# A change to a kernel

A Trainium2 kernel in raw Bass. Each change is traced through the code before it is run; then its result is given, and at the end why.

## The inputs

From the reference program:

~~~python
D_MODEL = 1024
BATCH = 1
SEQ = 1024
DEPTH = 2
DEC_BATCH = 8
DEC_SEQ = 8
PAST_LEN = 2048
PAGE_SIZE = 128
N_EVEN = (DEPTH + 1) // 2
N_ODD = DEPTH // 2
HALF_W = D_MODEL // 2
H_A = 4
DV_A = HALF_W // H_A
DK_A = DV_A // 2
RET_CHUNK = 128
RET_THETA = 10000.0
G_B = 4
DG_B = HALF_W // G_B
MLP_CHUNK = 128
H_C = 4
DK_C = 128
DV_C = HALF_W // H_C
HGRN_CHUNK = 64
HD_D = 64
HQ_D = HALF_W // HD_D
HKV_D = 2
WINDOW = 128
ROPE_THETA = 500000.0
ROT_DIM_D = HD_D // 4
N_MEM = 256
H_X = 4
HD_X = 128
D_FF = ((8 * D_MODEL // 3 + 255) // 256) * 256
CONV_W = 3
EPS = 1e-6
EVEN_SIZES = (H_A * DK_A, H_A * DK_A, H_A * DV_A, H_A * DV_A, G_B * DG_B, G_B * DG_B)
ODD_SIZES = (H_C * DK_C, H_C * DK_C, H_C * DV_C, H_C * DV_C, HQ_D * HD_D, HKV_D * HD_D, HKV_D * HD_D)
EVEN_OUT = H_A * DV_A + G_B * DG_B
ODD_OUT = H_C * DV_C + HQ_D * HD_D
kernel_name = 'hybrid_retention_gmlp_hgrn2_swa_step'
F32 = jnp.float32
~~~

The reference program's inputs, by name, type and shape:

~~~text
x_prompt: float32 [1, 1024, 1024]
x_sample: float32 [8, 8, 1024]
state_ret: float32 [1, 8, 4, 64, 128]
state_hgrn: float32 [1, 8, 4, 128, 128]
cache_swa_k: float32 [1, 8, 128, 2, 64]
cache_swa_v: float32 [1, 8, 128, 2, 64]
cache_mem_k: float32 [2, 8, 256, 4, 128]
cache_mem_v: float32 [2, 8, 256, 4, 128]
state_ffn_conv: float32 [2, 8, 2, 2816]
mem_prompt: float32 [1, 256, 1024]
norm_mix_g: float32 [2, 1024]
norm_mem_g: float32 [2, 1024]
norm_ffn_g: float32 [2, 1024]
ev_w_in: float32 [1, 1024, 2560]
ev_w_out: float32 [1, 1024, 1024]
ret_gn_g: float32 [1, 4, 128]
mlp_norm_g: float32 [1, 4, 128]
mlp_w_s: float32 [1, 4, 128, 128]
mlp_b_s: float32 [1, 4, 128]
od_w_in: float32 [1, 1024, 2816]
od_w_out: float32 [1, 1024, 1024]
hgrn_lb_logits: float32 [2, 512]
hgrn_onorm_g: float32 [1, 4, 128]
swa_qnorm_g: float32 [1, 64]
swa_knorm_g: float32 [1, 64]
swa_sinks: float32 [1, 8]
mem_w_q: float32 [2, 1024, 512]
mem_w_kv: float32 [2, 1024, 1024]
mem_qnorm_g: float32 [2, 128]
mem_knorm_g: float32 [2, 128]
mem_w_o: float32 [2, 512, 1024]
ffn_w_gate: float32 [2, 1024, 2816]
ffn_w_up: float32 [2, 1024, 2816]
ffn_conv_w: float32 [2, 3, 2816]
ffn_conv_b: float32 [2, 2816]
ffn_w_down: float32 [2, 2816, 1024]
~~~

## The kernel

This version passes the check below. Parts that the changes do not touch are left out, as marked.

~~~python
from contextlib import ExitStack
import numpy as np
import concourse.bass as bass
from concourse import mybir
F32 = mybir.dt.float32
F32R = mybir.dt.float32r
ALU = mybir.AluOpType
ACT = mybir.ActivationFunctionType
AX = mybir.AxisListType
STOP = 999
DUMP = False
P = 128
D = 1024
KT = D // P
SEQ, NB, NS = 1024, 8, 8
S = NB * NS
T = SEQ + S
NBLK = SEQ // P
HEADS = 4
# ... lines 20 to 22 left out
MEM = 256
# ... lines 24 to 27 left out
TOK = [(j * P, P) for j in range(NBLK)] + [(SEQ, S)]
LEVELS = 7
FIRST = 16
class Count:
    def __init__(self, sem):
        self.sem, self.base = sem, 0
    def at(self, n):
        return n + self.base
    def adds(self, n):
        self.base += n
class Chain:
    def __init__(self, sem):
        self.sem, self.n, self.term = sem, 0, None
# ... lines 41 to 46 left out
        self.term, self.start, self.per = i * per, self.n, per
    def leave(self, rounds):
# ... lines 49 to 57 stand in the diff
class Lead:
    def __init__(self, srcs, gain=None, inv=None, spill=False, reload=None, arriving=None):
        self.srcs, self.gain, self.inv, self.spill, self.reload, self.arriving = srcs, gain, inv, spill, reload, arriving
# ... lines 61 to 65 left out
def _build(nc, io, ctx):
# ... lines 67 to 84 left out
    X, _ = place("residual", KT * T)
    Hf, at = place("work_h", 2 * KT * T)
    HHf, _ = place("moving_hi", KT * T, F32R, at)
    HLf, _ = place("moving_lo", KT * T, F32R, at + KT * T)
    Rf, at = place("work_r", 13 * T)
    HIDH, _ = place("hidden_hi", PART * T, F32R, at)
    HIDL, _ = place("hidden_lo", PART * T, F32R, at + PART * T)
    Wf, at = place("work_w", 6 * D)
    WRAW = [place(f"w_raw{s}", D, F32, at + s * D)[0] for s in range(2)]
    WHI = [place(f"w_hi{s}", D, F32R, at + (2 + s) * D)[0] for s in range(2)]
    WLO = [place(f"w_lo{s}", D, F32R, at + (4 + s) * D)[0] for s in range(2)]
    CST, _ = place("constants", 4 * T + 1408)
    COS, SIN, SPARE, MASK = CST[:, 0:T], CST[:, T:2 * T], tiled(CST[:, 2 * T:4 * T]), CST[:, 4 * T:4 * T + 1408]
    IDENT, ROT, ONES, ONES128, ONES64 = (place(n, P)[0] for n in ("ident", "rot", "ones1024", "ones128", "ones64"))
    GAIN, _ = place("gains", 3 * KT)
    COL, _ = place("columns", 64)
    SM, _ = place("small", 80)
    EPSC, _ = place("eps", 1)
    ONE, _ = place("one", 1)
    CENTER, _ = place("center", P)
    ctx.enter_context(nc.sbuf_tensor("slab", [P, slab[0]], F32))
    X, H, R = tiled(X), tiled(Hf), tiled(Rf)
    HH, HL, HIDH, HIDL = tiled(HHf), tiled(HLf), tiled(HIDH), tiled(HIDL)
    OT = X
# ... lines 109 to 111 left out
    def view(flat, at, *dims):
        n = 1
        for d in dims:
            n *= d
        v = flat[:, at:at + n]
        if len(dims) == 2:
            v = v.rearrange("p (a b) -> p a b", b=dims[1])
        if len(dims) == 3:
            v = v.rearrange("p (a b c) -> p a b c", b=dims[1], c=dims[2])
        return v
    act_own, dve_own, pool_own = Chain(sem("act_own")), Chain(sem("dve_own")), Chain(sem("pool_own"))
    w_loaded = [count(f"w_loaded{s}") for s in range(2)]
    w_split = count("w_split")
    prefetched = [0]
    ahead = [False]
# ... lines 127 to 132 left out
    def load(pairs, zero=()):
# ... lines 134 to 136 left out
            def _(pool):
                for z in zero:
                    nc.gpsimd.memset(z, 0.0).then_inc(cleared.sem, 1)
            @block.sync
            def _(sp):
                if zero:
                    sp.wait_ge(cleared.sem, cleared.at(len(zero)))
                for dst, src in pairs:
                    sp.dma_start(dst, src).then_inc(loaded.sem, 16)
                sp.wait_ge(loaded.sem, loaded.at(16 * len(pairs)))
        loaded.adds(16 * len(pairs))
        cleared.adds(len(zero))
    def slot(buf, kt):
        return buf[:, 0:kt * P].rearrange("p (k n) -> p k n", n=P)
    def chunk(w, kt, c):
        return w.rearrange("(k p) n -> p k n", p=P)[:, :, bass.ds(c * P, P)]
    def rounds(eng, chunks, body, start=0, chain=None, per=0):
# ... lines 154 to 169 left out
    def load_weights(sp, pick, chunks, then, o=0, all_split=False):
        def body(c, s, i):
            sp.wait_ge(w_split.sem, w_split.at(c + (o - 1)))
            src, kt = pick(c, s, i)
            sp.dma_start(slot(WRAW[s], kt), src).then_inc(w_loaded[s].sem, 16)
        rounds(sp, chunks, body, start=1 if prefetched[0] else 0)
        prefetched[0] = 0
        if then:
            pick2, n2 = then
            for c in range(min(2, n2)):
                sp.wait_ge(w_split.sem, w_split.at(o + (chunks if all_split else last_user(c, chunks) + 1)))
                src, kt = pick2(c, c, 0)
                sp.dma_start(slot(WRAW[c], kt), src).then_inc(w_loaded[c].sem, 16)
            prefetched[0] = min(2, n2)
    def halve(eng, s, kt):
        raw, hi, lo = (b[s][:, 0:kt * P] for b in (WRAW, WHI, WLO))
        if eng is nc.gpsimd:
            own = pool_own
            nc.gpsimd.tensor_tensor(hi, raw, ONE.to_broadcast([P, kt * P]), ALU.mult).then_inc(own.sem, 1)
        else:
            own = dve_own
# ... lines 191 to 203 stand in the diff
            pool.wait_ge(w_loaded[0].sem, w_loaded[0].at(8 * o + 16 * ((chunks + 1) // 2) + 16))
            pool.wait_ge(tile_full.sem, tile_full.at(o + last_user(0, chunks) + 1))
            halve(nc.gpsimd, 0, then[0](0, 0, 0)[1])
# ... lines 207 to 212 left out
    def columns(w, kt, n=None):
# ... lines 214 to 219 left out
    squared, square_used, summed, rooted = count("squared"), count("square_used"), count("summed"), count("rooted")
    hi_made, lo_made = count("hi_made"), count("lo_made")
    arrived = [count(f"x_arrived{q}") for q in range(KT // 2)]
    SQ, ACC = [R[:, 9, :], R[:, 10, :]], R[:, 11, :]
    def lead_scalar(act, lead):
        for t, x in enumerate(lead.srcs):
            if lead.arriving and t % 2 == 0:
                act.wait_ge(arrived[t // 2].sem, 16)
            act.activation(HH[:, t, :], x, ACT.Copy, scale=1.0 if lead.gain is None else GAIN[:, lead.gain + t:lead.gain + t + 1]).then_inc(hi_made.sem, 1)
        if lead.inv is not None:
            for k, x in enumerate(lead.srcs):
                if k >= 2:
                    act.wait_ge(square_used.sem, square_used.at(k - 1))
                act.activation(SQ[k % 2], x, ACT.Square).then_inc(squared.sem, 1)
            act.wait_ge(summed.sem, summed.at(1))
            act.activation(lead.inv[:, 0:1024].rearrange("p (a b) -> p a b", b=512), PS[:, 6:8, :], ACT.Sqrt, bias=EPSC[:, 0:1])
            act.activation(lead.inv[:, 1024:T], PS[:, 2, 448:512], ACT.Sqrt, bias=EPSC[:, 0:1]).then_inc(rooted.sem, 1)
    def lead_vector(dve, lead):
        for t, x in enumerate(lead.srcs):
            dve.wait_ge(hi_made.sem, hi_made.at(t + 1))
            if lead.gain is None:
                last = dve.tensor_tensor(HL[:, t, :], x, HH[:, t, :].bitcast(F32), ALU.subtract)
            else:
# ... lines 243 to 254 stand in the diff
        if lead.spill:
# ... lines 256 to 261 stand in the diff
        if lead.reload is not None:
            reloaded.adds(16 * KT)
# ... lines 264 to 270 stand in the diff
            if lead and lead.spill:
                store(sp, io["yT"].rearrange("(k p) t -> p k t", p=P), X[:, :, :])
            if lead and lead.reload is not None:
# ... lines 274 to 279 left out
            for dst, src in loads:
                sp.dma_start(dst, src).then_inc(loaded.sem, 16)
            load_weights(sp, pick, chunks, then, all_split=split_on == "vector")
            if loads:
                sp.wait_ge(loaded.sem, loaded.at(16 * len(loads)))
# ... lines 285 to 292 stand in the diff
            pe.wait_ge(w_split.sem, w_split.at(c + (o + 1)))
            pe.wait_ge(tile_free.sem, tile_free.at(c + (o - 1)))
        def body(c, s, i, norm=False):
            hi, lo = slot(WHI[s], kt), slot(WLO[s], kt)
            ready(c)
            for n, (a, m) in enumerate(spans):
                if norm and n == 2:
                    pe.wait_ge(square_used.sem, square_used.at(KT))
# ... lines 301 to 321 left out
                    turn(c - 1)
            turn(chunks - 1)
# ... lines 324 to 330 stand in the diff
        again = chunks if to.rows is not None or to.rotate else to.norm[2] if to.norm else 0
        ranges = [(0, 512), (512, 512), (1024, 64)]
        def tile(c):
# ... lines 334 to 341 stand in the diff
                    if c >= again:
                        return
                    if in_place or to.norm:
                        pe.wait_ge(activated.sem, activated.at(c + 1))
                    else:
                        pe.wait_ge(tile_free.sem, tile_free.at(c + 1))
                    for q, (toks, j) in enumerate(groups):
                        n = 3 * c + q
                        b, w = ranges[q]
                        if n >= 2:
                            pe.wait_ge(taken.sem, taken.at(n - 1))
# ... lines 353 to 365 left out
                def _(dve):
                    split_weights(nc.vector, kt, chunks, skip)
            elif lead or to.times is not None or to.residual:
                @block.vector
                def _(dve):
# ... lines 371 to 383 left out
                    def norm(c):
# ... lines 385 to 391 left out
                    def rotate_tile(c):
# ... lines 393 to 395 left out
                        for q, (b, w) in enumerate(ranges):
                            n = 3 * c + q
                            dve.wait_ge(turned.sem, turned.at(n + 1))
                            dve.tensor_tensor(partner[:, b:b + w], PS[:, 6 + n % 2, 0:w], sin[:, b:b + w], ALU.mult).then_inc(taken.sem, 1)
                        dve.tensor_tensor(whole(c), whole(c), cos, ALU.mult).then_inc(dve_own.sem, 1)
                        dve.wait_ge(taken.sem, taken.at(3 * c + 3))
                        dve.wait_ge(dve_own.sem, dve_own.next())
                        dve.tensor_tensor(whole(c), whole(c), partner, ALU.add).then_inc(dve_own.sem, 1)
# ... lines 404 to 417 left out
            def _(act):
                def body(c, s, i):
                    if to.times is None:
                        act.wait_ge(tile_full.sem, tile_full.at(c + 1))
                        for ps, a, m, rows in pieces(3 * s, spans):
                            last = act.activation(cut(to.buf, tile(c), a, m, rows), ps, to.func or ACT.Copy)
                        last.then_inc(tile_free.sem, 1)
                    elif to.func:
# ... lines 426 to 432 stand in the diff
                        return
                    for q, (toks, j) in enumerate(groups):
                        n = 3 * c + q
                        b, w = ranges[q]
                        if to.norm and q == 0 and c:
                            act.wait_ge(normed.sem, normed.at(c))
                        act.wait_ge(turned.sem, turned.at(n + 1))
                        if to.norm:
                            act.activation(to.norm[4][:, b:b + w], PS[:, 6 + n % 2, 0:w], ACT.Sqrt, bias=EPSC[:, 0:1]).then_inc(taken.sem, 1)
                        else:
                            m = toks[0][1]
                            ps = PS[0:m, 6 + n % 2, 0:len(toks) * P].rearrange("p (j n) -> p j n", n=P)
                            act.activation(to.rows[0:m, j:j + len(toks), c * P:(c + 1) * P], ps, ACT.Copy).then_inc(taken.sem, 1)
                def square(c):
# ... lines 447 to 451 left out
                    act.activation(to.norm[3], whole(c), ACT.Square).then_inc(activated.sem, 1)
# ... lines 453 to 465 left out
                elif not to.residual and (to.times is None or to.func):
                    rounds(act, chunks, body)
        counted(chunks)
        loaded.adds(16 * len(loads))
        if lead:
# ... lines 471 to 478 stand in the diff
        turned = count("turned_rows")
        with nc.Block() as block:
            @block.tensor
            def _(pe):
                for b, (srcs, dsts) in enumerate(pairs):
                    for x, v in enumerate(srcs):
                        m = v.shape[1]
                        last = pe.transpose(PS[0:m, b, x * P:(x + 1) * P], v, IDENT[:, :])
                    last.then_inc(turned.sem, 1)
            @block.scalar
            def _(act):
                for b, (srcs, dsts) in enumerate(pairs):
                    act.wait_ge(turned.sem, turned.at(b + 1))
                    m = srcs[0].shape[1]
                    ps = PS[0:m, b, 0:len(srcs) * P].rearrange("p (j n) -> p j n", n=P)
                    for dst, c in dsts:
                        act.activation(dst, ps[:, :, c], ACT.Copy)
# ... lines 496 to 500 left out
    def cut(buf, tile, a, m, rows):
        v = buf[:, bass.ds(tile, 1), a:a + m].rearrange("p a b -> p (a b)")
        return v.rearrange("p (r b) -> p r b", r=rows) if rows > 1 else v
# ... lines 504 to 510 stand in the diff
        n_t, n_p = len(srcs), len(pieces(0, spans))
        def sums(t):
            return 3 if center else 3 * (t % 2)
        with nc.Block() as block:
            @block.tensor
            def _(pe):
# ... lines 517 to 525 left out
                for t in range(n_t):
                    if center and t + 1 < n_t:
                        take_mean(t + 1)
                    pe.wait_ge(squared.sem, squared.at(t + 1))
# ... lines 530 to 537 left out
            def _(act):
                def square(t):
# ... lines 540 to 547 left out
                    act.activation(scratch[t % 2], srcs[t], ACT.Square).then_inc(squared.sem, 1)
                square(0)
                for t in range(n_t):
# ... lines 551 to 555 left out
                    for ps, a, m, rows in pieces(sums(t), spans):
                        act.activation(shaped(scratch[2 + t % 2], a, m, rows), ps, ACT.Sqrt, bias=EPSC[:, 0:1]).then_inc(rooted.sem, 1)
            @block.vector
            def _(dve):
                if center:
                    dve.tensor_tensor(CENTER, IDENT, ones, ALU.subtract).then_inc(turned.sem, 1)
                for t in range(n_t):
                    dve.wait_ge(rooted.sem, rooted.at(n_p * (t + 1)))
                    inv = scratch[2 + t % 2]
# ... lines 565 to 570 stand in the diff
                    for t in range(n_t):
                        pool.wait_ge(scaled.sem, scaled.at(t + 1))
                        nc.gpsimd.tensor_tensor(dsts[t], srcs[t], times[t], ALU.mult)
            if loads:
                @block.sync
                def _(sp):
                    for dst, src in loads:
                        sp.dma_start(dst, src).then_inc(loaded.sem, 16)
                    sp.wait_ge(loaded.sem, loaded.at(16 * len(loads)))
# ... lines 580 to 586 left out
    def rotate(tiles, scratch):
        rotated, taken, cosined, added = count("rotated"), count("rotated_taken"), count("rotated_cos"), count("rotated_added")
        with nc.Block() as block:
            @block.tensor
            def _(pe):
                for t, x in enumerate(tiles):
                    if t >= 2:
                        pe.wait_ge(taken.sem, taken.at(t - 1))
                    for n, (a, m) in enumerate(SPANS):
                        last = pe.matmul(PS[:, 3 * (t % 2) + n, 0:m], ROT[:, :], x[:, a:a + m], start=True, stop=True)
                    last.then_inc(rotated.sem, 1)
            @block.gpsimd
            def _(pool):
                for t, x in enumerate(tiles):
                    pool.wait_ge(rotated.sem, rotated.at(t + 1))
                    nc.gpsimd.tensor_tensor(x, x, COS[:, :], ALU.mult).then_inc(cosined.sem, 1)
            @block.vector
            def _(dve):
                for t, x in enumerate(tiles):
# ... lines 606 to 610 left out
                    last.then_inc(taken.sem, 1)
                    dve.wait_ge(cosined.sem, cosined.at(t + 1))
                    dve.wait_ge(taken.sem, taken.at(t + 1))
                    dve.tensor_tensor(x, x, scratch[t % 2], ALU.add).then_inc(added.sem, 1)
# ... lines 615 to 619 left out
    with nc.Block() as block:
        consts = [(IDENT[:, :], io["ident"]), (GAIN[:, :], io["gain0"])]
        @block.sync
        def _(sp):
            for dst, src in consts:
                sp.dma_start(dst, src).then_inc(loaded.sem, 16)
            for c in range(2):
                sp.dma_start(slot(WRAW[c], KT), chunk(io["ev_w_in"][:, 512:1024], KT, c)).then_inc(w_loaded[c].sem, 16)
            prefetched[0] = 2
            sp.wait_ge(loaded.sem, loaded.at(16 * len(consts)))
        @block.gpsimd
# ... lines 631 to 644 stand in the diff
    loaded.adds(16 * 2)
    env = Shared()
    env.COL = COL
    env.COS = COS
    env.CST = CST
    env.EPSC = EPSC
    env.GAIN = GAIN
    env.H = H
    env.HH = HH
    env.HHf = HHf
    env.HIDH = HIDH
    env.HIDL = HIDL
    env.HL = HL
    env.HLf = HLf
    env.Hf = Hf
    env.IDENT = IDENT
    env.MASK = MASK
    env.ONES128 = ONES128
    env.ONES64 = ONES64
    env.OT = OT
    env.ONE = ONE
    env.OTf = OTf
    env.PS = PS
    env.PSf = PSf
    env.R = R
    env.ROT = ROT
    env.Rf = Rf
    env.SIN = SIN
    env.SM = SM
    env.SPARE = SPARE
    env.WHI = WHI
    env.WLO = WLO
    env.WRAW = WRAW
    env.Wf = Wf
    env.X = X
    env.act_own = act_own
    env.chunk = chunk
    env.count = count
    env.cut = cut
    env.dve_own = dve_own
    env.load = load
    env.loaded = loaded
    env.pieces = pieces
    env.pool_own = pool_own
    env.project = project
    env.rotate = rotate
    env.slot = slot
    env.store = store
    env.stored = stored
    env.stores = stores
    env.tile_norm = tile_norm
    env.view = view
    env.ahead = ahead
    env.load_weights = load_weights
    env.split_weights = split_weights
    env.split_ahead = split_ahead
    env.lo_made = lo_made
    env.rounds = rounds
# ... lines 703 to 708 stand in the diff
    env.turn_rows = turn_rows
    env.tile_full = tile_full
    env.tile_free = tile_free
    n_stage = [0]
    def run(f, *a, **k):
        n_stage[0] += 1
        if STOP < 999 and n_stage[0] <= STOP:
            print(n_stage[0], f.__name__, end=" ")
        if n_stage[0] <= STOP:
            f(*a, **k)
# ... lines 719 to 724 left out
def _layer0(nc, io, env, run):
    g = env
    X, H, OT, R, Rf, Hf, OTf, PS, PSf, view, count, P_ = g.X, g.H, g.OT, g.R, g.Rf, g.Hf, g.OTf, g.PS, g.PSf, g.view, g.count, P
    MASK, COS, SIN, COL, SM, IDENT = g.MASK, g.COS, g.SIN, g.COL, g.SM, g.IDENT
    act_own, dve_own = g.act_own, g.dve_own
    HHL = (g.HH, g.HL)
# ... lines 731 to 735 left out
    SAMPLE_STATE = view(Hf, 4 * T, NB, 2, 256)
# ... lines 737 to 740 left out
    INV = g.SPARE[:, 1, :]
    ws = [g.columns(w_in[:, 512 * i:512 * (i + 1)], KT, 4) for i in range(5)]
    out = g.columns(io["ev_w_out"], KT, 8)
    run(g.project, ws[1][0], HHL, KT, 4, To(OT, times=INV, rows=VA), then=ws[4], lead=Lead([X[:, k, :] for k in range(KT)], gain=0, inv=INV, arriving=True), loads=tables)
    run(g.project, ws[4][0], HHL, KT, 4, To(OT, func=ACT.Gelu, times=INV, rows=VB), then=ws[0])
    centered, squared, var, rooted, rows = (count(n) for n in ("gate_centered", "gate_squared", "gate_var", "gate_rooted", "gate_rows"))
    V3 = VB.rearrange("p n (g d) -> p (n g) d", d=P)
    V_SQ = [(view(OTf, 4 * T, 32, P), slice(0, 32)), (view(g.CST, 0, 4, P), slice(32, 36))]
    mean, inv = SM[:, 0:36], SM[:, 36:72]
# ... lines 750 to 773 left out
        act.activation(inv, inv, ACT.Sqrt, scale=1.0 / P, bias=g.EPSC[:, 0:1]).then_inc(rooted.sem, 1)
    run(g.project, ws[0][0], HHL, KT, 4, To(R, 0, times=INV, rotate=(g.ROT, COS, SIN, OT[:, 0, :])), then=ws[2])
    run(g.project, ws[2][0], HHL, KT, 4, To(OT, 0, func=ACT.Silu, times=INV), then=ws[3], meanwhile=Meanwhile([center_rows, scale_rows, gain_rows], root_rows))
    for c in (centered, squared, var, rooted, rows):
        c.adds(1)
    run(g.project, ws[3][0], HHL, KT, 4, To(OT, 4, func=ACT.Gelu, times=INV), then=out)
    def clear_state():
        run(g.load, [(SAMPLE_STATE[64 * hh:64 * hh + 64, :, pr, 128 * hh:128 * hh + 128],
                      io["state_ret"].rearrange("b (t e) k v -> t e k b v", e=2)[pr, hh])
                     for hh in range(2) for pr in range(2)],
            zero=(SAMPLE_STATE[0:64, :, :, 128:256], SAMPLE_STATE[64:128, :, :, 0:128]))
# ... lines 785 to 866 left out
            def _(act):
                for j, (a, m) in enumerate(TOK):
                    act.wait_ge(o_ready.sem, o_ready.at(j + 1))
                    act.activation(H[:, 0:4, a:a + m], PS[:, 3, :].rearrange("p (h n) -> p h n", n=P)[:, :, 0:m], ACT.Copy).then_inc(o_out.sem, 1)
# ... lines 871 to 879 left out
            def _(dve):
                for pr in range(2):
                    dve.tensor_tensor(VBD[0:S, pr], VA[0:S, 8, pr * 256:(pr + 1) * 256].unsqueeze(1).to_broadcast([S, NB, 256]),
                                      RC[0:S, 12:20].unsqueeze(2).to_broadcast([S, NB, 256]), ALU.mult).then_inc(spread.sem, 1)
                for pr in range(2):
                    for c in range(4):
                        dve.wait_ge(made.sem, made.at(pr * 4 + c + 1))
                        s = SAMPLE_STATE[:, 2 * c:2 * c + 2, pr, :]
                        dve.scalar_tensor_tensor(s, s, RC[:, 10 + pr:11 + pr], PS[:, pr * 4 + c, :].rearrange("p (a b) -> p a b", b=256),
                                                 ALU.mult, ALU.add).then_inc(updated.sem, 1)
            @block.tensor
            def _(pe):
                for pr in range(2):
                    pe.wait_ge(spread.sem, spread.at(pr + 1))
                    for c in range(4):
                        pe.matmul(PS[:, pr * 4 + c, :], KD[0:S, pr, :], VBD[0:S, pr, 2 * c:2 * c + 2, :].rearrange("p a b -> p (a b)"), start=True, stop=True).then_inc(made.sem, 1)
            @block.sync
            def _(sp):
                out = io["ret_state_prompt"].rearrange("(t e) k v -> t e k v", e=2)
                for hh in range(2):
                    g.store(sp, out[:, hh].rearrange("t k v -> k t v"), STATE[NBLK % 2][64 * hh:64 * hh + 64, :, hh * P:(hh + 1) * P])
                sp.wait_ge(updated.sem, updated.at(8))
                out = io["ret_state_sample"].rearrange("b (t e) k v -> t e k b v", e=2)
                for pr in range(2):
                    for hh in range(2):
                        g.store(sp, out[pr, hh], SAMPLE_STATE[64 * hh:64 * hh + 64, :, pr, hh * P:(hh + 1) * P])
                sp.wait_ge(g.stored.sem, g.stored.at(g.stores[0]))
# ... lines 907 to 909 left out
    WT, BT, TRI = view(MASK[:, :], 0, 4, P), view(MASK[:, :], 512, 4, P), view(MASK[:, :], 1024, P)
    WTS = MASK[0:S, 1152:1408].rearrange("p (g t) -> p g t", t=S)
    TRIS, BTS = COS[0:S, 512:576], view(COS[:, :], 576, 4, NS)
    run(g.tile_norm, [H[:, h, :] for h in range(4)], [OT[:, h, :] for h in range(4)], g.ONES128[:, :], [COL[:, h:h + 1] for h in range(4)],
        [H[:, 4 + i, :] for i in range(4)], center=True, times=[OT[:, h, :] for h in range(4)],
        loads=[(WT, io["mlp_wT"].rearrange("g s t -> s g t")), (BT, io["mlp_b_s"].partition_broadcast(P)), (TRI, io["tri"]),
               (WTS, io["mlp_wTs"].rearrange("g s t -> s g t")), (TRIS, io["tri_s"]), (BTS, io["mlp_b_s"].partition_broadcast(P)[:, :, 0:NS])])
    def gate_mix():
        mixed, taken, causal = count("gate_mixed"), count("gate_taken"), count("gate_causal")
        with nc.Block() as block:
            @block.sync
            def _(sp):
                g.store(sp, io["chunk_v_sample"], VB[0:S, 8, :])
                sp.wait_ge(g.stored.sem, g.stored.at(g.stores[0]))
            @block.tensor
            def _(pe):
                pe.wait_ge(causal.sem, causal.at(2))
                for j, (a, m) in enumerate(TOK):
                    if j >= 2:
                        pe.wait_ge(taken.sem, taken.at(j - 1))
                    w = WT if j < NBLK else WTS
                    for q in range(4):
                        last = pe.matmul(PS[:, j % 2, q * P:q * P + m], VB[0:m, j, q * P:(q + 1) * P], w[0:m, q, 0:m], start=True, stop=True)
                    last.then_inc(mixed.sem, 1)
            @block.vector
            def _(dve):
                dve.tensor_tensor(WT, WT, TRI.unsqueeze(1).to_broadcast([P, 4, P]), ALU.mult).then_inc(causal.sem, 1)
                dve.tensor_tensor(WTS, WTS, TRIS.unsqueeze(1).to_broadcast([S, 4, S]), ALU.mult).then_inc(causal.sem, 1)
# ... lines 938 to 944 stand in the diff
                        for q in range(4):
# ... lines 946 to 953 stand in the diff
    run(gate_mix)
    run(g.project, out[0], HHL, KT, 8, To(residual=True), then=g.columns(io["mem_w_kv"][0], KT, 8), lead=Lead([OT[:, t, :] for t in range(KT)], reload=io["xT"]),
        loads=_memory_loads(g, io, 0))
def _attend(nc, g, units, scale, room):
    count, PS, view, Hf, SM, dve_own = g.count, g.PS, g.view, g.Hf, g.SM, g.dve_own
# ... lines 959 to 974 left out
    with nc.Block() as block:
# ... lines 976 to 1005 left out
        def _(dve):
# ... lines 1007 to 1028 left out
            def norm(u):
# ... lines 1030 to 1081 left out
    def __init__(self, rows, G, W, keys, scores, outputs, place, bank, first=True, last=True, mask=None, sink=None):
        self.rows, self.G, self.W, self.keys, self.scores, self.outputs, self.place = rows, G, W, keys, scores, outputs, place
        self.bank, self.first, self.last, self.mask, self.sink = bank, first, last, mask, sink
# ... lines 1085 to 1087 left out
def _memory(nc, io, env, run, l):
    g = env
    H, OT, R, Rf, Hf, OTf, view, COL = g.H, g.OT, g.R, g.Rf, g.Hf, g.OTf, g.view, g.COL
# ... lines 1091 to 1094 left out
    CST = g.CST
# ... lines 1096 to 1101 left out
            def _(act):
                act.activation(MTH, MT, ACT.Copy).then_inc(halved.sem, 1)
            @block.vector
            def _(dve):
                dve.wait_ge(halved.sem, halved.at(1))
                dve.tensor_tensor(MTL, MT, MTH.bitcast(F32), ALU.subtract)
# ... lines 1108 to 1111 left out
    run(g.project, g.columns(w_kv, KT)[0], (MTH, MTL), KT, 8, To(KV, 0), spans=((0, MEM),), then=w_q, split_on="vector")
# ... lines 1113 to 1115 left out
    INV = R[:, 12, :]
    run(g.project, w_q[0], (g.HH, g.HL), KT, 4, To(R, 4, times=INV, norm=(g.ONES128, COL[:, 9:10], 4, CST[:, 0:T], CST[:, T:2 * T])), then=w_o, lead=Lead([g.X[:, k, :] for k in range(KT)], gain=KT, inv=INV))
# ... lines 1118 to 1121 left out
            def _(sp):
                for bt in range(2):
                    for dst, src in caches(bt):
                        sp.dma_start(dst, src).then_inc(cached[bt].sem, 16)
            @block.gpsimd
            def _(pool):
                for z in QZ:
                    nc.gpsimd.memset(z, 0.0).then_inc(zeroed.sem, 1)
            @block.vector
            def _(dve):
                dve.wait_ge(zeroed.sem, zeroed.at(len(QZ)))
                for b in range(NB):
                    for h in range(HEADS):
                        i = (b % 4) * HEADS + h
                        dve.tensor_copy(QZ[2 * (b // 4) + i // 8][:, i % 8, i * NS:(i + 1) * NS], Q[:, h, SEQ + b * NS:SEQ + (b + 1) * NS])
# ... lines 1137 to 1156 left out
    def sample_unit(bt, bank):
        KC, VC = view(Hf, bt * 8192, 16, MEM), view(Hf, bt * 8192 + 4096, 8, 512)
# ... lines 1159 to 1174 left out
    run(_attend, nc, g, [prompt_unit(j) for j in range(NBLK)] + [sample_unit(0, 0), sample_unit(1, 1)], HD_X ** -0.5, CST)
# ... lines 1176 to 1180 left out
            def _(sp):
                g.store(sp, io["mem_kT_prompt"][l].rearrange("h d m -> d h m"), MK)
                g.store(sp, io["mem_v_prompt"][l].rearrange("(k p) n -> p k n", p=P), MV)
                sp.wait_ge(g.stored.sem, g.stored.at(g.stores[0]))
    run(keep_memory)
    run(g.project, w_o[0], (g.HH, g.HL), 4, 8, To(residual=True), then=_gate_and_up(g, io, l, 0, PART), lead=Lead([OUT[:, h, :] for h in range(HEADS)]),
        loads=_conv_loads(g, io, l))
HD_X = 128
def _feed_forward(nc, io, env, run, l):
    g = env
    X, H, OT, R, OTf, PS, view, count, dve_own, act_own = g.X, g.H, g.OT, g.R, g.OTf, g.PS, g.view, g.count, g.dve_own, g.act_own
# ... lines 1192 to 1194 left out
    at = 2 * GW + 2 * T
    PAST, TAPS = (dst for dst, src in _conv_loads(g, io, l))
    KEEP = view(g.CST, at + FT * 20, FT, 18)
    INV = R[:, 12, :]
    parts, o = [], 0
    for first in range(0, FT, PART):
# ... lines 1201 to 1204 left out
    def steps():
        ws = []
        for first, tiles, o_hidden, o_down in parts:
# ... lines 1208 to 1211 left out
    def feed_forward():
        convolved, gelued, made = count("ff_convolved"), count("ff_gelued"), count("ff_made")
        full, free = g.tile_full, g.tile_free
        lead = Lead([X[:, k, :] for k in range(KT)], gain=2 * KT, inv=INV)
        skip = g.ahead[0]
        g.ahead[0] = l == 0
        with nc.Block() as block:
# ... lines 1219 to 1227 left out
                        g.store(sp, io["yT"][c * P:(c + 1) * P, :], X[:, c, :])
                sp.wait_ge(g.stored.sem, g.stored.at(g.stores[0]))
# ... lines 1230 to 1236 stand in the diff
                def tile_halved(k):
                    pe.wait_ge(g.lo_made.sem, g.lo_made.at(k + 1))
                for first, tiles, o_hidden, o_down in parts:
                    def tile_made(k):
                        pe.wait_ge(made.sem, made.at(first + k + 1))
                    g.products(pe, (g.HH, g.HL), KT, 2 * tiles, SPANS, None if first else tile_halved, not first, o=o_hidden)
                    g.products(pe, (g.HIDH, g.HIDL), tiles, 8, SPANS, tile_made, o=o_down)
            @block.scalar
            def _(act):
                g.lead_scalar(act, lead)
                with act.Fori(0, FT // 2) as i:
                    for t in range(2):
                        act.wait_ge(convolved.sem, convolved.at(i * 2 + (t + 1)))
                        act.activation(CONV[t], CONV[t], ACT.Gelu).then_inc(gelued.sem, 1)
# ... lines 1251 to 1256 left out
            def hidden_tile(dve, i, t, first, o):
                G, C = GATE[t], CONV[t]
# ... lines 1259 to 1315 left out
    at = 2 * (2 + SEQ + NB * (2 + NS)) + 2 * T
    return [(g.view(g.CST, at, FT, NB * 2), io["conv_past"][l]), (g.view(g.CST, at + FT * 16, FT, 4), io["conv_taps"][l])]
def _gate_and_up(g, io, l, first, tiles):
    ws = io["ffn_w_gate"][l], io["ffn_w_up"][l]
    return (lambda c, s, i: (g.chunk(ws[s], KT, i + first), KT)), 2 * tiles
def _layer1(nc, io, env, run):
    g = env
    X, H, OT, R, Rf, Hf, OTf, PS, PSf, view, count = g.X, g.H, g.OT, g.R, g.Rf, g.Hf, g.OTf, g.PS, g.PSf, g.view, g.count
    MASK, COS, SIN, COL, SM, IDENT, SPARE = g.MASK, g.COS, g.SIN, g.COL, g.SM, g.IDENT, g.SPARE
    act_own, dve_own = g.act_own, g.dve_own
    HHL = (g.HH, g.HL)
# ... lines 1327 to 1332 left out
    def lower_bound():
        peaked, exped = count("lb_peaked"), count("lb_exped")
        a, b, m = COL[:, 16:20], COL[:, 20:24], COL[:, 24:28]
        with nc.Block() as block:
            @block.vector
            def _(dve):
# ... lines 1339 to 1343 left out
                dve.tensor_tensor(m, a, b, ALU.add).then_inc(dve_own.sem, 1)
# ... lines 1345 to 1351 left out
            def _(act):
                act.wait_ge(peaked.sem, peaked.at(1))
                act.activation(COL[:, 16:24], COL[:, 16:24], ACT.Exp).then_inc(exped.sem, 1)
# ... lines 1355 to 1357 left out
    INV = SPARE[:, 1, :]
    ws = [g.columns(w_in[:, 512 * i:512 * (i + 1)], KT, 4) for i in range(5)]
# ... lines 1360 to 1367 stand in the diff
    DB = OT[:, 3, :]
    HALF = P // 2
# ... lines 1370 to 1375 left out
    def hgrn(h):
        intra, inter = h < HEADS, h > 0
# ... lines 1378 to 1390 left out
        with nc.Block() as block:
# ... lines 1392 to 1558 left out
            def _(pe):
# ... lines 1560 to 1619 left out
                if intra:
                    score(5)
                    score(6)
                    score(7)
            if inter:
# ... lines 1625 to 1630 stand in the diff
                    g.store(sp, io["hgrn_state_sample"].rearrange("b h k v -> h k b v")[i], S0)
                    sp.wait_ge(g.stored.sem, g.stored.at(g.stores[0]))
        if intra:
# ... lines 1634 to 1636 left out
        if inter:
            g.loaded.adds(16)
            for c, n in ((start, 1), (bexp, 1), (dexp, 1), (qkd, 1), (turned, 1), (turned_out, 1), (kv, 2), (chained, NBLK),
                         (o_ready, 1), (o_sample, 1), (o_taken, 1), (vspread, 1), (s_in, 2)):
                c.adds(n)
    io_onehot = COL[:, 28:36]
    run(g.load, [(io_onehot, io["onehot"])])
# ... lines 1644 to 1658 stand in the diff
    QZ, QC = view(Rf, T + 5376, 2, 4, P), view(Rf, T + 6400, 2, P)
# ... lines 1660 to 1670 stand in the diff
    run(g.project, w_kv[0], HHL, KT, 2, To(R, 8, times=INV, norm=(g.ONES64, COL[:, 37:38], 1, R[:, 10, :], R[:, 11, :])), then=out)
    run(g.turn_rows, [([V[:, a:a + m] for a, m in toks], [(VD[0:toks[0][1], j:j + len(toks), 0, 0:64], slice(0, 64)), (VD[0:toks[0][1], j:j + len(toks), 1, 64:128], slice(64, 128))])
                      for toks, j in ((TOK[0:4], 0), (TOK[4:8], 4), (TOK[8:9], 8))])
    qk = [OT[:, 4 + i, :] for i in range(4)] + [KD]
    run(g.rotate, qk, [H[:, 6, :], H[:, 7, :]])
    def spread_queries():
        with nc.Block() as block:
            @block.vector
            def _(dve):
                dve.tensor_scalar(COL[:, 40:50], COL[:, 40:50], -1.0, None, ALU.mult).then_inc(dve_own.sem, 1)
                dve.wait_ge(dve_own.sem, dve_own.next())
                for bt in range(2):
                    for b in range(4):
                        a = SEQ + (bt * 4 + b) * NS
                        src = OT[:, 4:8, a:a + NS]
                        dve.tensor_copy(QC[:, bt, b * 32:(b + 1) * 32].rearrange("p (i t) -> p i t", t=NS), src)
                        dve.tensor_copy(QZ[:, bt, b, b * 32:(b + 1) * 32].rearrange("p (i t) -> p i t", t=NS), src)
    run(spread_queries)
    def prompt_unit(j, s):
        a = j * P
        first = a if j == 0 else a - P
        W = a + P - first
# ... lines 1693 to 1706 left out
        return Unit(P, 4, W, [(x, P) for x in range(0, W, P)], scores, outputs, place, j % 2, s == 0, s == 1, mask, SINK[:, 4 * s:4 * s + 4])
# ... lines 1708 to 1725 left out
    run(_attend, nc, g, [prompt_unit(j, s) for j in range(NBLK) for s in range(2)] + [sample_unit(bt, s) for bt in range(2) for s in range(2)],
        64 ** -0.5, Hf)
# ... lines 1728 to 1741 left out
    run(g.project, out[0], HHL, KT, 8, To(residual=True), then=g.columns(io["mem_w_kv"][1], KT, 8), lead=Lead([OT[:, t, :] for t in range(KT)], reload=io["yT"]),
        loads=_memory_loads(g, io, 1))
def _rope_tables(heads, dim, rot, theta):
    half = rot // 2
    inv = (np.float32(theta) ** (-np.arange(half, dtype=np.float32) / np.float32(half))).astype(np.float32)
# ... lines 1747 to 1764 left out
        same = (n[:S, None] // NS) == (n[None, :S] // NS)
# ... lines 1766 to 1784 left out
        same = (n[:, None] // w) == (n[None, :] // w)
# ... lines 1786 to 1863 left out
    io, arrays = {}, {}
# ... lines 1865 to 1867 left out
        io[name] = nc.dram_tensor(f"in_{name}", a.shape, F32, kind="ExternalInput").ap()
    for name, shape in outs.items():
        io[name] = nc.dram_tensor(f"out_{name}", shape, F32, kind="ExternalOutput").ap()
# ... lines 1871 to 1883 left out
~~~

## The check

Each version is built for the chip and then run in the instruction-level simulator with its race detector on. The run must end, and the outputs must be finite and agree with the reference within bounds. A version can fail by a data race, a semaphore race, a deadlock, NaN or inf, wrong values, a read of memory that it has not written, or a refusal by the build. The simulator fills memory that was never written with NaN and refuses most reads of bytes that still belong to an earlier tile. The race detector takes semaphore waits and drains, with what follows from them, as order. Queue order serves between TensorE's matmuls and transposes, except in the row-tile case below; on another engine it does not order a compute instruction's write after an earlier compute instruction's read, whatever the distance. It also counts as data races, when nothing orders them, two engines on one PSUM bank and 32-partition quadrant, reads included; two matmuls from different row tiles of one tiling mode into one bank and quadrant; and two Pool instructions in which different Q7 cores both read or both write the same 16 partitions, the cores being counted from each operand's start partition. A wait on an engine's compute instruction covers its earlier compute instructions. Most reads of SBUF or PSUM bytes last written under another tensor's name are refused, padding included.

## Change 1, to the kernel above

~~~diff
--- before.py
+++ after.py
@@ -49,9 +49,9 @@
         assert self.n - self.start == self.per, (self.n - self.start, self.per)
         self.n, self.term = self.start + rounds * self.per, None
 class To:
-    def __init__(self, buf=None, first=0, func=None, times=None, rows=None, residual=False, norm=None, rotate=None):
+    def __init__(self, buf=None, first=0, func=None, times=None, rows=None, residual=False, norm=None, rotate=None, into=None):
         self.buf, self.first, self.func, self.times, self.rows, self.residual = buf, first, func, times, rows, residual
-        self.norm, self.rotate = norm, rotate
+        self.norm, self.rotate, self.into = norm, rotate, into
 class Meanwhile:
     def __init__(self, vector, scalar):
         self.vector, self.scalar = vector, scalar
@@ -191,13 +191,16 @@
             nc.vector.tensor_copy(hi, raw).then_inc(own.sem, 1)
         eng.wait_ge(own.sem, own.next())
         eng.tensor_tensor(lo, raw, hi.bitcast(F32), ALU.subtract).then_inc(w_split.sem, 1)
-    def split_weights(eng, kt, chunks, skip, o=0):
+    def split_weights(eng, kt, chunks, skip, o=0, between=None):
         def body(c, s, i):
             eng.wait_ge(w_loaded[s].sem, w_loaded[s].at(i * 16 + (8 * o + 16)))
             eng.wait_ge(tile_full.sem, tile_full.at(c + (o - 1)))
             halve(eng, s, kt)
         if skip and chunks > 1:
             body(1, 1, 0)
+        if between:
+            assert skip
+            between()
         rounds(eng, chunks, body, start=1 if skip else 0, chain=pool_own if eng is nc.gpsimd else dve_own, per=1)
     def split_ahead(pool, chunks, then, o=0):
         if then:
@@ -243,12 +246,6 @@
                 last = dve.scalar_tensor_tensor(HL[:, t, :], x, GAIN[:, lead.gain + t:lead.gain + t + 1], HH[:, t, :].bitcast(F32), ALU.mult, ALU.subtract)
             last.then_inc(lo_made.sem, 1)
         if lead.inv is not None:
-            dve.wait_ge(squared.sem, squared.at(2))
-            dve.tensor_tensor(ACC, SQ[0], SQ[1], ALU.add).then_inc(square_used.sem, 2)
-            for k in range(2, KT):
-                dve.wait_ge(square_used.sem, square_used.at(k))
-                dve.wait_ge(squared.sem, squared.at(k + 1))
-                dve.tensor_tensor(ACC, ACC, SQ[k % 2], ALU.add).then_inc(square_used.sem, 1)
             dve.wait_ge(rooted.sem, rooted.at(1))
             dve.reciprocal(lead.inv, lead.inv).then_inc(dve_own.sem, 1)
             dve.wait_ge(dve_own.sem, dve_own.next())
@@ -256,6 +253,13 @@
             dve.wait_ge(stored.sem, stores[0])
         if lead.reload is not None:
             dve.wait_ge(reloaded.sem, reloaded.at(16 * KT))
+    def lead_pool(pool):
+        pool.wait_ge(squared.sem, squared.at(2))
+        nc.gpsimd.tensor_tensor(ACC, SQ[0], SQ[1], ALU.add).then_inc(square_used.sem, 2)
+        for k in range(2, KT):
+            pool.wait_ge(square_used.sem, square_used.at(k))
+            pool.wait_ge(squared.sem, squared.at(k + 1))
+            nc.gpsimd.tensor_tensor(ACC, ACC, SQ[k % 2], ALU.add).then_inc(square_used.sem, 1)
     def lead_counted(lead):
         hi_made.adds(len(lead.srcs))
         lo_made.adds(len(lead.srcs))
@@ -264,7 +268,7 @@
         if lead.inv is not None:
             for c, n in ((squared, KT), (square_used, KT), (summed, 1), (rooted, 1)):
                 c.adds(n)
-    def moved_in(block, pick, kt, chunks, then, lead, split_on="gpsimd", loads=()):
+    def moved_in(block, pick, kt, chunks, then, lead, split_on="gpsimd", loads=(), after_split=None):
         skip, ahead[0] = ahead[0], bool(then)
         @block.sync
         def _(sp):
@@ -285,8 +289,10 @@
         @block.gpsimd
         def _(pool):
             if split_on == "gpsimd":
-                split_weights(nc.gpsimd, kt, chunks, skip)
+                split_weights(nc.gpsimd, kt, chunks, skip, between=(lambda: lead_pool(pool)) if lead and lead.inv is not None else None)
             split_ahead(pool, chunks, then)
+            if after_split:
+                after_split(pool)
         return skip
     def products(pe, src, kt, chunks, spans, paced=None, norm=False, turn=None, o=0):
         def ready(c):
@@ -324,7 +330,7 @@
         else:
             rounds(pe, chunks, body, start=1 if paced else 0)
     def project(pick, src, kt, chunks, to, spans=SPANS, then=None, lead=None, split_on="gpsimd",
-                loads=(), meanwhile=None):
+                loads=(), meanwhile=None, zero=()):
         turned, taken, activated, normed = count("tile_turned"), count("turned_taken"), count("activated"), count("head_normed")
         groups = [(TOK[j:j + 4], j) for j in range(0, 9, 4)]
         in_place = to.times is not None and to.func is not None
@@ -334,8 +340,14 @@
             return c % 2 if to.rows is not None else c + to.first
         def whole(c):
             return to.buf[:, tile(c), :]
+        def after_split(pool):
+            for z in zero:
+                nc.gpsimd.memset(z, 0.0)
+            for c in range(chunks if to.into else 0):
+                pool.wait_ge(activated.sem, activated.at(c + 1))
+                nc.gpsimd.tensor_tensor(to.into[c], to.into[c], whole(c), ALU.mult)
         with nc.Block() as block:
-            skip = moved_in(block, pick, kt, chunks, then, lead, split_on, loads)
+            skip = moved_in(block, pick, kt, chunks, then, lead, split_on, loads, after_split)
             @block.tensor
             def _(pe):
                 def turn(c):
@@ -426,7 +438,7 @@
                         act.wait_ge(tile_free.sem, tile_free.at(c + 1))
                         x = to.buf[:, bass.ds(tile(c), 1), :].rearrange("p a b -> p (a b)")
                         last = act.activation(x, x, to.func)
-                        if to.rows is not None:
+                        if to.rows is not None or to.into:
                             last.then_inc(activated.sem, 1)
                 def take(c):
                     if c >= again:
@@ -471,8 +483,8 @@
             lead_counted(lead)
         turned.adds(3 * again)
         taken.adds(3 * again)
-        if again and (in_place or to.norm):
-            activated.adds(again)
+        if to.into or again and (in_place or to.norm):
+            activated.adds(again or chunks)
         if to.norm:
             normed.adds(again)
     def turn_rows(pairs):
@@ -504,7 +516,7 @@
     def shaped(v, a, m, rows):
         v = v[:, a:a + m]
         return v.rearrange("p (r b) -> p r b", r=rows) if rows > 1 else v
-    def tile_norm(srcs, dsts, ones, gains, scratch, width=T, center=False, times=None, loads=()):
+    def tile_norm(srcs, dsts, ones, gains, scratch, width=T, center=False, times=None, loads=(), split_next=False):
         spans = SPANS if width == T else ((0, width),)
         squared, summed, rooted = count("tile_squared"), count("tile_summed"), count("tile_rooted")
         meaned, centered, scaled, turned = count("tile_meaned"), count("tile_centered"), count("tile_scaled"), count("tile_center_made")
@@ -565,6 +577,12 @@
                     dve.reciprocal(inv, inv).then_inc(dve_own.sem, 1)
                     dve.wait_ge(dve_own.sem, dve_own.next())
                     dve.scalar_tensor_tensor(srcs[t] if times else dsts[t], srcs[t], gains[t], inv, ALU.mult, ALU.mult).then_inc(scaled.sem, 1)
+            if split_next:
+                @block.gpsimd
+                def _(pool):
+                    pool.wait_ge(w_loaded[0].sem, w_loaded[0].at(16))
+                    halve(nc.gpsimd, 0, KT)
+                    ahead[0] = True
             if times:
                 @block.gpsimd
                 def _(pool):
@@ -631,14 +649,18 @@
         def _(pool):
             for v, x in ((ONES, 1.0 / D), (ONES128, 1.0 / P), (EPSC, EPS), (ONES64, 0.0), (ONE, 1.0)):
                 nc.gpsimd.memset(v, x).then_inc(pool_own.sem, 1)
+            pool_own.n = 8
             pool.wait_ge(pool_own.sem, 5)
-            nc.gpsimd.memset(view(Rf, 4 * T + 4608, 9, 512)[64:128, 8, :], 0.0)
-            nc.gpsimd.memset(ONES64[0:64, 0:64], 1.0 / 64)
-            nc.gpsimd.memset(ONES64[64:128, 64:128], 1.0 / 64)
+            nc.gpsimd.memset(view(Rf, 4 * T + 4608, 9, 512)[64:128, 8, :], 0.0).then_inc(pool_own.sem, 1)
+            nc.gpsimd.memset(ONES64[0:64, 0:64], 1.0 / 64).then_inc(pool_own.sem, 1)
+            nc.gpsimd.memset(ONES64[64:128, 64:128], 1.0 / 64).then_inc(pool_own.sem, 1)
+            pool.wait_ge(pool_own.sem, 8)
+            pool.wait_ge(w_loaded[0].sem, w_loaded[0].at(16))
             pool.sem_inc(tile_full.sem, FIRST)
             pool.sem_inc(tile_free.sem, FIRST)
             pool.sem_inc(w_split.sem, FIRST)
-        pool_own.n = 5
+            halve(nc.gpsimd, 0, KT)
+            ahead[0] = True
         tile_full.adds(FIRST)
         tile_free.adds(FIRST)
         w_split.adds(FIRST)
@@ -703,6 +725,10 @@
     env.columns = columns
     env.products = products
     env.lead_scalar = lead_scalar
+    env.lead_pool = lead_pool
+    env.prefetched = prefetched
+    env.halve = halve
+    env.w_loaded = w_loaded
     env.lead_vector = lead_vector
     env.lead_counted = lead_counted
     env.counted = counted
@@ -938,7 +964,7 @@
                 for j, (a, m) in enumerate(TOK):
                     dve.wait_ge(mixed.sem, mixed.at(j + 1))
                     ps = PS[:, j % 2, :].rearrange("p (g t) -> p g t", t=P)
-                    tmp = view(Hf, (j % 2) * 512, 4, P)
+                    tmp = view(Hf, j * 512, 4, P)
                     if j < NBLK:
                         last = dve.tensor_tensor(tmp, ps, BT, ALU.add)
                     else:
@@ -946,8 +972,12 @@
                             last = dve.tensor_tensor(tmp[:, q, 0:S].rearrange("p (b t) -> p b t", t=NS), ps[:, q, 0:S].rearrange("p (b t) -> p b t", t=NS),
                                                      BTS[:, q, :].unsqueeze(1).to_broadcast([P, NB, NS]), ALU.add)
                     last.then_inc(taken.sem, 1)
-                    dve.wait_ge(taken.sem, taken.at(j + 1))
-                    dve.tensor_tensor(OT[:, 4:8, a:a + m], OT[:, 4:8, a:a + m], tmp[:, :, 0:m], ALU.mult)
+            @block.gpsimd
+            def _(pool):
+                for j, (a, m) in enumerate(TOK):
+                    pool.wait_ge(taken.sem, taken.at(j + 1))
+                    tmp = view(Hf, j * 512, 4, P)
+                    nc.gpsimd.tensor_tensor(OT[:, 4:8, a:a + m], OT[:, 4:8, a:a + m], tmp[:, :, 0:m], ALU.mult)
         mixed.adds(9)
         taken.adds(9)
         causal.adds(2)
@@ -1230,7 +1260,7 @@
             @block.gpsimd
             def _(pool):
                 for i, ((pick, chunks), kt, o, then) in enumerate(steps()):
-                    g.split_weights(nc.gpsimd, kt, chunks, skip if i == 0 else True, o)
+                    g.split_weights(nc.gpsimd, kt, chunks, skip if i == 0 else True, o, between=(lambda: g.lead_pool(pool)) if i == 0 else None)
                     g.split_ahead(pool, chunks, then, o)
             @block.tensor
             def _(pe):
@@ -1360,8 +1390,8 @@
     run(g.project, ws[2][0], HHL, KT, 4, To(OT, times=INV, rows=IC), then=ws[0], lead=Lead([X[:, k, :] for k in range(KT)], gain=0, inv=INV, spill=True))
     run(g.project, ws[0][0], HHL, KT, 4, To(R, 0, func=ACT.Silu, times=INV), then=ws[1])
     run(g.project, ws[1][0], HHL, KT, 4, To(R, 4, func=ACT.Sigmoid, times=INV))
-    CHAIN, S0 = view(g.Wf, 0, NBLK, P), view(g.Wf, 1024, NB, P)
-    E = [g.Wf[:, 2048 + i * T:2048 + (i + 1) * T] for i in range(3)]
+    CHAIN, S0 = view(g.Wf, 3 * T, NBLK, P), view(g.Wf, 3 * T + 1024, NB, P)
+    E = [g.Wf[:, i * T:(i + 1) * T] for i in range(3)]
     KTS = g.Wf[:, 2048 + 3 * T:2048 + 3 * T + P]
     KTK, VBD = view(COS[:, :], 0, NBLK, P), view(SIN[:, :], 0, NB, P)
     SUMS, SCORES = [OT[:, 4, :], OT[:, 5, :]], [OT[:, 6, :], OT[:, 7, :]]
@@ -1625,6 +1655,10 @@
                 @block.sync
                 def _(sp):
                     sp.dma_start(S0, io["state_hgrn"].rearrange("b h k v -> h k b v")[i]).then_inc(g.loaded.sem, 16)
+                    if not intra:
+                        for c in range(2):
+                            sp.dma_start(g.slot(g.WRAW[c], KT), ws[3][0](c, c, 0)[0]).then_inc(g.w_loaded[c].sem, 16)
+                        g.prefetched[0] = 2
                     sp.wait_ge(chained.sem, chained.at(NBLK))
                     g.store(sp, io["hgrn_state_prompt"][i], CHAIN[:, NBLK - 1, :])
                     sp.wait_ge(s_in.sem, s_in.at(2))
@@ -1644,15 +1678,7 @@
     for h in range(HEADS + 1):
         run(hgrn, h)
     run(g.tile_norm, [OT[:, h, :] for h in range(4)], [OT[:, h, :] for h in range(4)], g.ONES128[:, :],
-        [COL[:, 12 + h:13 + h] for h in range(4)], [OT[:, 4 + i, :] for i in range(4)])
-    run(g.project, ws[3][0], HHL, KT, 4, To(OT, 4, func=ACT.Silu, times=INV), then=ws[4])
-    def apply_gate():
-        with nc.Block() as block:
-            @block.vector
-            def _(dve):
-                for t in range(4):
-                    dve.tensor_tensor(OT[:, t, :], OT[:, t, :], OT[:, 4 + t, :], ALU.mult)
-    run(apply_gate)
+        [COL[:, 12 + h:13 + h] for h in range(4)], [OT[:, 4 + i, :] for i in range(4)], split_next=True)
     KD, V = R[:, 8, :], R[:, 9, :]
     VD = view(Rf, T, 9, 2, P)
     KC, VC = view(Rf, T + 2304, NB, WIN), view(Rf, T + 3328, NB, 2, P)
@@ -1660,11 +1686,12 @@
     BAND, SMASK = view(MASK[:, :], 0, MEM), view(MASK[:, :], MEM, 2, 192)
     SINK, SINKR = COL[:, 40:48], COL[:, 48:50]
     halves = [(slice(0, 64), 0, slice(0, 64)), (slice(64, 128), 1, slice(64, 128))]
-    run(g.load, [(g.ROT[:, :], io["swa_rot"]), (COS[:, :], io["swa_cos"]), (SIN[:, :], io["swa_sin"]), (MASK[:, 0:640], io["swa_masks"]),
+    swa_loads = [(g.ROT[:, :], io["swa_rot"]), (COS[:, :], io["swa_cos"]), (SIN[:, :], io["swa_sin"]), (MASK[:, 0:640], io["swa_masks"]),
                  (COL[:, 36:37], io["swa_qnorm_g"]), (COL[:, 37:38], io["swa_knorm_g"]), (SINK, io["swa_sinks"].partition_broadcast(P)),
                  (SINKR, io["swa_sinks_rows"]), (KC, io["cache_swa_kT"].rearrange("b d w -> d b w")),
                  (VC[:, :, 0, 0:64], io["cache_swa_v"][:, :, 0:64].rearrange("b w d -> w b d")),
-                 (VC[:, :, 1, 64:128], io["cache_swa_v"][:, :, 64:128].rearrange("b w d -> w b d"))],
+                 (VC[:, :, 1, 64:128], io["cache_swa_v"][:, :, 64:128].rearrange("b w d -> w b d"))]
+    run(g.project, ws[3][0], HHL, KT, 4, To(OT, 4, func=ACT.Silu, times=INV, into=[OT[:, h, :] for h in range(4)]), then=ws[4], loads=swa_loads,
         zero=(VC[:, :, 0, 64:128], VC[:, :, 1, 0:64], VD[:, :, 0, 64:128], VD[:, :, 1, 0:64], QZ))
     w_kv, out = g.columns(w_in[:, 2560:2816], KT, 2), g.columns(io["od_w_out"], KT, 8)
     run(g.project, ws[4][0], HHL, KT, 4, To(OT, 4, times=INV, norm=(g.ONES64, COL[:, 36:37], 4, R[:, 10, :], R[:, 11, :])), then=w_kv)
~~~

### Trace

1. Hunks in order.
 - `To` gains `into`.
 - `split_weights` gains `between`, run after `body(1, 1, 0)` and guarded by `assert skip`.
 - The square sums (SQ = R 9 and 10, ACC = R 11) leave `lead_vector` for `lead_pool`, on `squared` and `square_used`.
 - `moved_in` and `project` gain `after_split`, which does `zero` memsets and the `into` product on `activated`.
 - `tile_norm` gains `split_next`.
 - The start block halves weight chunk 0 and renumbers `pool_own`.
 - `gate_mix` moves its multiply to Pool with nine `tmp` blocks in Hf.
 - The feed-forward passes `lead_pool`.
 - CHAIN, S0 and E move inside Wf, and the last `hgrn` prefetches `ws[3]`.
 - `apply_gate` goes away, and its load joins the `ws[3]` project.

2. Start block: do the counts of `pool_own` agree? Five memsets give 5, three more give 8, and `pool_own.n = 8`. `halve` adds one and waits `own.next()`, which is 9. The wait at 8 is needed: the memsets of `[64:128]` start at partition 64, so core 0 writes there what core 4 writes in `halve`. `pool.wait_ge(pool_own.sem, 8)` separates them. ONE is covered by the same wait, and WRAW[0] by `w_loaded[0].at(16)`.

3. Does `w_split` stay in step? It goes to 16 by `sem_inc`, then 17 by `halve`; the base becomes 16 by `w_split.adds(FIRST)`. PE's chunk 0 waits at(1) = 17. The loader's chunk 2 also waits at(c-1) = 17. `ahead[0] = True` makes the first project skip chunk 0, so the splits there are 1, 2, 3, and the total remains one per chunk.

4. `lead_pool`. The first add posts 2, so `square_used` is 2. Trip k=2 waits at(2) and `squared.at(3)`, and posts 3. Trip k=7 waits at(7) and `squared.at(8)`, and posts 8. ScalarE's square k waits at(k-1), so square 2 waits at(1) and square 7 at(6). Square 7 overwrites SQ[1], last read by the add of k=5, which posts 6. PE waits at(KT) = 8. Each ACC read follows its write through `square_used`.

5. What did DVE lose? It lost the waits on `squared` and `square_used`. It still has `rooted.at(1)`. ScalarE waits `summed` before Sqrt, and the norm path has PE wait at(KT) before n == 2. So later DVE writes into X or R remain behind the squares and the Pool adds, by that chain.

6. Can `between` deadlock? Pool halves chunk 1 first, so `w_split` reaches 2 and PE can run chunk 0 and chunk 1 up to its norm at n == 2. `lead_pool` then needs only ScalarE's squares, which need source data and `square_used`. Chunk 2's split waits for tile_full at(1), which PE posts after chunk 0, before its norm. PE's norm needs the sums already issued on Pool before that point. No cycle appears.

7. Does `assert skip` hold at each lead with `inv`? The first project has `ahead` from the start block. The memory query project follows one with `then=w_q`, whose `split_ahead` runs on Pool even with `split_on="vector"`. The feed-forward follows `then=_gate_and_up`. Layer 1's first project follows `g.ahead[0] = l == 0`. All four are true.

8. `gate_mix`. `tmp` for j=8 ends at 9*512 = 4608 of Hf's 17408. That covers H 0 to 3 and part of H 4: the sources and a scratch tile of the finished `tile_norm`, and SAMPLE_STATE, whose stores were awaited through `g.stored`. Block j is written once, so no reuse needs a wait. Pool waits `taken.at(j+1)` and reads `tmp[:, :, 0:m]`; for j=8, m is 64 and four DVE writes fill `0:S`, the increment on the last covering the earlier ones. PE still waits `taken.at(j-1)` for the bank. Pool touches only SBUF, which the Trainium skill's rule on PSUM requires of GpSimd.

9. Wf layout. E occupies 0 to 3264, CHAIN 3264 to 4288, S0 4288 to 5312, and KTS begins at 2048+3264 = 5312 and ends at 5440 of 6144. No two overlap. The prefetch writes WRAW, 0 to 2048, over E[0] and part of E[1]. Does the last `hgrn` (h=4, `intra` false) touch E? Its E users are in left-out lines. The prefetch is under `if not intra`, so h=0..3, which compute a new head, are not exposed; no printed line of the inter part names E. This remains the one unproved place.

10. Prefetch accounting. Two DMAs add 16 to `w_loaded[0]` and `w_loaded[1]`, and `prefetched[0] = 2`. `split_next` waits `w_loaded[0].at(16)`, and chunk 1's split waits `w_loaded[1].at(16)`. In the `ws[3]` project, four chunks load as 0, 1 (early), 2, 3; `split_ahead` for the next weights waits 16*2+16 = 48 on slot 0, made by chunks 0, 2 and the next 0. The bytes are written and read as `w_raw0`. WHI[0] (2048 to 3072) and WLO[0] (4096 to 5120) overlay E, CHAIN and S0, but the `hgrn` block ends with the `g.stored` wait, and the halving is in a later block.

11. The `into` product. For c=0, DVE scales the tile and posts `tile_free`; ScalarE waits at(1), applies Silu to OT[4], and posts `activated`. Pool waits at(1) and multiplies OT[0] by OT[4]. The last trip c=3 waits at(4) and uses OT[7]. `activated.adds(again or chunks)` adds 4, since `again` is 0. These Pool instructions come after all splits, so they starve no PE work.

12. The merged load. Targets are COS, SIN, MASK 0 to 640, ROT, COL 36 to 50 and Rf from T on. The project reads INV in SPARE[:, 1], which is CST 3T to 4T, and HHL in Hf; it writes OT. It has no lead, so SQ and ACC are idle. KTK and VBD in COS and SIN belonged to `hgrn`. The memsets fill VC halves complementary to the DMA halves: `0, 64:128` against `0, 0:64`, so dropping the `cleared` wait leaves disjoint bytes. QZ ends at T+6400, below R 8. All memsets start at partition 0, so the Q7 cores match. `loaded.adds(16 * len(loads))` counts the 11 loads.

13. Weighing. No printed hunk yields a fault. The riskiest new access is the WRAW prefetch over E in the last `hgrn`; its placement under `if not intra` is what closes it as far as the printed code shows, with a possible race if a hidden inter line uses E[0] or E[1]. Next is ACC on Pool, closed by `square_used`. The forecast is a pass.

Verdict before the run: it passes the check (chance of passing: 82 in 100).

### Result

The version passed the check.

## Why change 1 passed

A near version failed with a data race:

~~~text
RaceCondition: Serialization hazard (Pool instruction with Q7 core 0 writing SBUF partitions 64-79 then Pool instruction with Q7 core 4 writing SBUF partitions 64-79): the earlier instruction is Pool instruction #12 and engine Pool is only synchronized with Pool instructions through #9 when the current instruction issues; two Q7 cores both reading, or both writing, the same 16 SBUF partitions at the same time can corrupt data and hang the Pool engine (seen on trn2 hardware). Make the Pool engine wait for the earlier instruction's completion before it issues the current one.
Earlier instruction:
[cut]
~~~

From that version to this one:

~~~diff
--- before.py
+++ after.py
@@ -650,9 +650,10 @@
             for v, x in ((ONES, 1.0 / D), (ONES128, 1.0 / P), (EPSC, EPS), (ONES64, 0.0), (ONE, 1.0)):
                 nc.gpsimd.memset(v, x).then_inc(pool_own.sem, 1)
-            pool_own.n = 5
+            pool_own.n = 8
             pool.wait_ge(pool_own.sem, 5)
-            nc.gpsimd.memset(view(Rf, 4 * T + 4608, 9, 512)[64:128, 8, :], 0.0)
-            nc.gpsimd.memset(ONES64[0:64, 0:64], 1.0 / 64)
-            nc.gpsimd.memset(ONES64[64:128, 64:128], 1.0 / 64)
+            nc.gpsimd.memset(view(Rf, 4 * T + 4608, 9, 512)[64:128, 8, :], 0.0).then_inc(pool_own.sem, 1)
+            nc.gpsimd.memset(ONES64[0:64, 0:64], 1.0 / 64).then_inc(pool_own.sem, 1)
+            nc.gpsimd.memset(ONES64[64:128, 64:128], 1.0 / 64).then_inc(pool_own.sem, 1)
+            pool.wait_ge(pool_own.sem, 8)
             pool.wait_ge(w_loaded[0].sem, w_loaded[0].at(16))
             pool.sem_inc(tile_full.sem, FIRST)
~~~

The place most easily broken is the start block on Pool. The change appends `halve(nc.gpsimd, 0, KT)`, whose operands start at partition 0, right after memsets on `[64:128]`. The cores are counted from each operand's start partition, so core 0 writes partitions 64-79 in such a memset, while core 4 writes them in `halve`. In this version the three late memsets each carry `.then_inc(pool_own.sem, 1)`, and `pool.wait_ge(pool_own.sem, 8)` stands before `halve`; `pool_own.n = 8` keeps the wait inside `halve` at 9.

The near version had no increment on those memsets and `pool_own.n = 5`, so Pool was synchronized only through the first five memsets. The message names a Pool instruction with core 0 writing partitions 64-79, then one with core 4 writing them; #12 is likely the last memset, `ONES64[64:128, 64:128]`, three after #9. The order of issue on Pool does not hold one core back for another.

The rule comes from the message. The Trainium skill's GPSIMD page agrees that consecutive Pool instructions are no barrier between Q7 cores. In the kernel before the change no `halve` stood in this block; the next Pool work came in a later block.

On a chip. No chip run of this version is shown, and a pass in the simulator leaves that open.

The trace in hindsight. Step 2 decided it: it named core 0 against core 4 on the `[64:128]` memsets and closed the pair with the wait at 8.

Step 1 calls the load that joins the `ws[3]` project that of `apply_gate`; it was a separate `run(g.load, ...)`. Step 5 holds: the wait on `square_used.at(KT)` keeps PE behind Pool's last add, and `summed` and `rooted` carry that order on to DVE. Step 8 holds; "part of H 4" is 256 columns (4608 - 4*1088), and as SAMPLE_STATE starts at `4 * T`, only its first 256 columns are touched. Step 12 says "All memsets start at partition 0"; the printed slices bear that out for VC and VD, and QZ, a full view of Rf, starts there too.

Step 9 rested on left-out lines of `hgrn`; the pass settles in the simulator that the prefetch into WRAW meets no unordered E access.

To carry over. When Pool work on operands starting at partition 0 is added in the same block behind Pool instructions that start at partition 64, check that a wait or an explicit drain covers the last of those instructions, and that the running count passed to later waits includes their increments.
